# A change to a kernel

A Trainium2 kernel in Tile. Each change is traced through the code before it is run; then its result is given, and at the end why.

## The inputs

From the reference program:

~~~python
D_MODEL = 1024
BATCH = 1
SEQ = 1024
DEPTH = 1
GRID_W = 64
CTX_LEN = 256
EPS = 1e-6
RET_HEADS = 4
RET_QK_DIM = 128
RET_V_DIM = 256
RET_QK_WIDTH = RET_HEADS * RET_QK_DIM
RET_V_WIDTH = RET_HEADS * RET_V_DIM
RET_CHUNK = 128
ROPE_BASE = 10000.0
HY_WIDTH = 512
HY_SHORT = 3
HY_POS_DIM = 33
HY_BANDS = (HY_POS_DIM - 1) // 2
HY_FFN = 64
HY_DECAY_TARGET = 1e-2
HY_FAST_PCT = 0.3
HY_SLOW_PCT = 1.5
N_GROUPS = 4
EXPERTS_PER_GROUP = 8
N_EXPERTS = N_GROUPS * EXPERTS_PER_GROUP
TOP_K = 2
EXPERT_HIDDEN = 512
MOE_BLOCK = 128
IN_WIDTH = 2 * RET_QK_WIDTH + 2 * RET_V_WIDTH + 3 * HY_WIDTH + 2 * D_MODEL
IN_SPLITS = (RET_QK_WIDTH, 2 * RET_QK_WIDTH, 2 * RET_QK_WIDTH + RET_V_WIDTH, 2 * RET_QK_WIDTH + 2 * RET_V_WIDTH, 2 * RET_QK_WIDTH + 2 * RET_V_WIDTH + 3 * HY_WIDTH, 2 * RET_QK_WIDTH + 2 * RET_V_WIDTH + 3 * HY_WIDTH + D_MODEL)
MLA_HEADS = 8
QK_NOPE = 64
QK_ROPE = 32
V_DIM = 64
Q_LORA = 384
KV_LORA = 256
Q_BLOCK = 128
MLA_OUT = MLA_HEADS * V_DIM
def setup_inputs(seed=0):
    out = dict(first_inputs(seed))
    for name, value in second_inputs(seed + 1).items():
        if name != "x":
            out[name + "_2"] = value
    return out
def setup_inputs(seed=0):
    import zlib
    import numpy as np
    out = dict(_drawn_inputs(seed))
    spreads = {}
    factors = {'hy_conv_b': 4.084,
     'hy_ffn_b1': 6.079,
     'hy_ffn_freq': 5.954,
     'hy_ffn_b2': 4.314,
     'router_group_b': 4.868,
     'router_expert_b': 4.748,
     'q_norm_g_2': 8.0,
     'kv_norm_g_2': 4.656,
     'k_k_2': 39.064,
     'k_a_2': 3.049,
     'lnx_g_2': 20.345,
     'lnx_b_2': 44.181,
     'gate_b_2': 6.03,
     'router_group_b_2': 12.191,
     'router_expert_b_2': 16.449,
     'norm_final_g_2': 7.869,
     'norm_ffn_g_2': 5.235}
    for name, (base, spread) in spreads.items():
        noise = np.random.default_rng([zlib.crc32(name.encode()), seed]).standard_normal(out[name].shape)
        drawn = base * np.exp(spread * noise) if base else spread * noise
        out[name] = jnp.asarray(drawn.astype(out[name].dtype))
    for name, factor in factors.items():
        out[name] = (out[name] * factor).astype(out[name].dtype)
    return out
~~~

## The kernel

This version passes the check below. Parts that the changes do not touch are left out, as marked.

~~~python
import math
from contextlib import ExitStack
import numpy as np
import concourse.bass as bass
import concourse.tile as tile
from concourse import mybir
from concourse.masks import make_identity
F32 = mybir.dt.float32
F32R = mybir.dt.float32r
BF = mybir.dt.bfloat16
I32 = mybir.dt.int32
U32 = mybir.dt.uint32
AF = mybir.ActivationFunctionType
OP = mybir.AluOpType
PSUM = bass.MemoryType.PSUM
DRAM = bass.MemoryType.DRAM
P = 128
S = 1024
D = 1024
# ... lines 20 to 23 left out
def dram(t, offset, ap):
    return bass.AP(tensor=t.tensor, offset=t.offset + offset, ap=ap)
class Kern:
    def __init__(self, ctx, tc, I, out, dbg=None):
        self.ctx, self.tc, self.nc, self.I, self.out, self.dbg = ctx, tc, tc.nc, I, out, dbg or {}
        nc = self.nc
        self.const = ctx.enter_context(tc.tile_pool(name="const", bufs=1))
        self.dr = ctx.enter_context(tc.tile_pool(name="dr", bufs=1, space=DRAM))
        self.ident = self.const.tile([P, P], F32, name="ident")
# ... lines 33 to 49 left out
    def load_w(self, pool, parts, kt, raw_bufs=2, bufs=12, half=4, eng=None, tag="", lazy=False, width=512, rpool=None, gain=None):
# ... lines 51 to 62 left out
        def one(i, r):
# ... lines 64 to 115 left out
    def ada_part(self, pool, psum, part, name, bufs=4):
        nc, I = self.nc, self.I
        aw = I["ada_w"][0]
        ps = psum.tile([P, 512], F32, name="pada", tag="pt")
        bias = pool.tile([P, 512], F32, name="ada_bias", bufs=1)
        for r in range(4):
            nc.gpsimd.dma_start(bias[32 * r:32 * r + 2], dram(I["ada_b"], part * 2048 + r * 512, [[0, 2], [1, 512]]))
# ... lines 123 to 133 left out
        for r in range(4):
            nc.vector.tensor_tensor(a[32 * r:32 * r + 2], ps[32 * r:32 * r + 2], bias[32 * r:32 * r + 2], OP.add)
        return a
    def rows_T(self, pool, psum, row, ntile, A, B, hi, lo, name):
# ... lines 138 to 142 left out
        for m in range(ntile):
# ... lines 144 to 147 left out
            if m % g == g - 1:
# ... lines 149 to 152 left out
                for k in range(KT):
                    pt = psum.tile([P, 512], F32, name="ptr", tag="pt")
                    for i in range(g):
                        nc.tensor.transpose(pt[:, i * P:(i + 1) * P], xs[m0 + i][:, k * P:(k + 1) * P], self.ident)
                    sl = slice(m0 * P, (m + 1) * P)
                    t = pool.tile([P, 512], F32, name="tT", bufs=2)
                    nc.scalar.activation(t[:, :g * P], pt[:, :g * P], AF.Identity, scale=A[:, k:k + 1], bias=B[:, k:k + 1])
                    self.split(t[:, :g * P], hi[:, k, sl], lo[:, k, sl], hi_eng=nc.vector,
                               lo_eng=nc.gpsimd if k % 2 else None)
    def loaded_rows(self, pool, src, bufs=6, tag="xrow"):
# ... lines 163 to 167 left out
    def mix1_in(self, exz):
# ... lines 169 to 185 left out
        with tc.tile_pool(name="a1", bufs=2) as pool, tc.tile_pool(name="a1t", bufs=2, space=PSUM) as pst, \
# ... lines 187 to 193 left out
            def features(rp, order, one):
                for b0 in range(0, len(order), 4):
                    fs = order[b0:b0 + 4]
                    parts, i = [], 0
                    while i < 4:
                        n = 1
                        while i + n < 4 and fs[i + n] == fs[i] + n:
# ... lines 201 to 204 left out
                    for j, f in enumerate(fs):
                        js = slice(j * P, (j + 1) * P)
                        dst = one(f)
                        for t2 in range(2):
                            ps = psm.tile([P, 512], F32, name="ps")
                            sl = slice(t2 * 512, (t2 + 1) * 512)
# ... lines 211 to 214 left out
            def gate(f):
                bcol = col["g_b"][:, f:f + 1] if f < 8 else col["bT"][:, f - 8:f - 7]
                to = self.gT[f * P:(f + 1) * P] if f < 8 else self.gates[(f - 20) * P:(f - 19) * P]
                def put(ps, sl):
                    t = t512()
                    nc.scalar.activation(t, ps, AF.Silu if f < 8 else AF.Sigmoid, bias=bcol)
                    nc.gpsimd.dma_start(to[:, sl], t)
                return put
            with tc.tile_pool(name="a1r", bufs=2, side="right") as rp, tc.tile_pool(name="fl", bufs=1, side="right") as fp, \
                    tc.tile_pool(name="flm", bufs=2, space=PSUM) as psf:
                with tc.tile_pool(name="a1x", bufs=2) as xp:
# ... lines 226 to 233 left out
                    for j in range(4):
                        nc.tensor.transpose(pt[:, j * P:(j + 1) * P], a0[:, j * P:(j + 1) * P], self.ident)
# ... lines 236 to 247 left out
            with tc.tile_pool(name="a1v", bufs=2) as rp:
                with tc.tile_pool(name="ad", bufs=1, side="right") as adp, \
                        tc.tile_pool(name="adm", bufs=1, space=PSUM) as adm:
                    with tc.tile_pool(name="a1q", bufs=2, side="right") as qp:
# ... lines 252 to 259 left out
                zp = exz.enter_context(tc.tile_pool(name="hyz", bufs=2, side="right"))
# ... lines 261 to 263 left out
                with tc.tile_pool(name="a1h", bufs=2) as hp:
                    x1f, vf = range(12, 16), range(16, 20)
                    x1 = [None]
                    def hy(f):
# ... lines 268 to 271 left out
                        def put(ps, sl):
                            nc.scalar.activation(ut[:, 1 + sl.start:1 + sl.stop], ps, AF.Identity,
                                                 bias=col["bT"][:, c:c + 1])
# ... lines 275 to 287 left out
                            if f in vf:
# ... lines 289 to 291 left out
                                for par in range(2):
                                    pt = pst.tile([P, 512], F32, name="ptz", tag="pt")
                                    for st in range(4):
                                        nc.tensor.transpose(pt[:, st * P:(st + 1) * P],
                                                            acc[:, 256 * st + par:256 * (st + 1):2], self.ident)
# ... lines 297 to 308 left out
    def qkv(self, wp, rp, qp, pst, psm, AB, hh, hl, t512):
# ... lines 310 to 312 left out
        for blk in (2, 3, 0, 1):
# ... lines 314 to 317 left out
            if blk == 2:
                ch = qp.tile([P, KT, CTX], F32R, name="ch", bufs=1)
                cl = qp.tile([P, KT, CTX], F32R, name="cl", bufs=1)
                with tc.tile_pool(name="a1c", bufs=2, side="right") as xp:
# ... lines 322 to 324 left out
            nc.gpsimd.dma_start(bb, dram(b_in, blk * 512, [[0, P], [1, 512]]))
            for m in range(NT + (2 if blk else 0)):
                H, L, mm_ = (hh, hl, m) if m < NT else (ch, cl, m - NT)
                sl = slice(mm_ * P, (mm_ + 1) * P)
                ps = psm.tile([P, 512], F32, name="ps")
# ... lines 330 to 341 left out
                cosb = rope[:, m, 0, None, :].to_broadcast([P, 4, P])
# ... lines 343 to 347 left out
                for s_ in range(2):
                    for a_ in range(2):
                        nc.gpsimd.tensor_tensor(uv[:, :, a_, s_], tv[:, :, a_, 1 - s_],
                                                sn[:, a_, None, s_].to_broadcast([P, 4, 32]), OP.mult)
# ... lines 352 to 355 left out
                for hd in range(4):
                    nc.tensor.transpose(pt[:, hd * P:(hd + 1) * P], r[:, hd * P:(hd + 1) * P], self.ident)
                rT = t512()
                nc.scalar.activation(rT, pt, AF.Copy)
# ... lines 360 to 366 left out
        nc.vector.tensor_scalar(x, ps, freq, fb, op0=OP.mult, op1=OP.add)
# ... lines 368 to 379 left out
    def filters(self, outer, psm):
        nc, tc, I = self.nc, self.tc, self.I
        filt = outer.tile([P, 8, 1024], F32, name="filt", bufs=1)
        with tc.tile_pool(name="fg", bufs=2, side="right") as pool:
            one = lambda shape, name: pool.tile(shape, F32, name=name, bufs=1)
            w1, w2, w3 = one([33, 64], "fw1"), one([64, 64], "fw2"), one([64, 1024], "fw3")
            cols = one([64, 8], "fcols")
            feats = one([33, S], "feats")
            nc.gpsimd.dma_start(feats, I["k_feats"])
            nc.gpsimd.dma_start(w1, I["hy_ffn_w1"][0])
            for i, n in enumerate(("hy_ffn_freq", "hy_ffn_b1", "hy_ffn_b2")):
                nc.gpsimd.dma_start(cols[:, i:i + 1], dram(I[n], 0, [[1, 64], [1, 1]]))
            nc.gpsimd.dma_start(w2, I["hy_ffn_w2"][0])
            nc.gpsimd.dma_start(w3, I["hy_ffn_w3"][0])
            tcol, delta = one([P, 8], "tcol"), one([P, 512], "delta")
            nc.gpsimd.dma_start(tcol, I["k_tcol"])
            nc.gpsimd.dma_start(delta, dram(I["k_delta"], 0, [[0, P], [1, 512]]))
            for i in (1, 2):
                nc.vector.tensor_tensor(cols[:, 2 + i:3 + i], cols[:, i:i + 1], cols[:, 0:1], OP.mult)
            hid = [one([64, S], f"hid{i}") for i in range(2)]
            for i in range(2):
                for t2 in range(2):
                    sl = slice(t2 * 512, (t2 + 1) * 512)
                    ps = psm.tile([P, 512], F32, name="ps")
                    nc.tensor.matmul(ps[:64], lhsT=(w1, w2)[i], rhs=(feats, hid[0])[i][:, sl], start=True, stop=True)
                    self.sin_of(pool, hid[i][:, sl], ps[:64], cols[:, 0:1], cols[:, 3 + i:4 + i], 64)
            ones = one([P, P], "ones")
            nc.gpsimd.memset(ones, 1.0)
            l1 = [psm.tile([P, 512], F32, name="l1") for d in range(2)]
            for i in range(8):
                dec = pool.tile([P, 512], F32, name="dec")
                nc.scalar.activation(dec, delta, AF.Exp, scale=tcol[:, i:i + 1])
                for d in range(2):
                    dl = slice(d * 512, (d + 1) * 512)
                    ps = psm.tile([P, 512], F32, name="ps")
# ... lines 415 to 419 left out
            inv = one([P, 1024], "inv")
            for d in range(2):
                nc.vector.reciprocal(inv[:, d * 512:(d + 1) * 512], l1[d])
# ... lines 423 to 425 left out
    def filters_f(self, filt, psm):
        nc, tc, I = self.nc, self.tc, self.I
        self.Hf = self.scratch("Hf", [4, 512, 512])
        with tc.tile_pool(name="ff", bufs=2, side="right") as pool:
            one = lambda shape, name: pool.tile(shape, F32, name=name, bufs=1)
            for c in range(2):
                E = one([P, 4, 512], "Eev")
                for par in range(2):
                    w = self.load_w(pool, [I["k_dft"][par * 2 + c]], 4, raw_bufs=3, bufs=2, half=1, tag="f", lazy=True)
                    acc = [psm.tile([P, 512], F32, name=("ps", "l1")[f % 2]) for f in range(4)]
# ... lines 436 to 446 left out
                    for f in range(4):
                        if par == 0:
                            nc.scalar.activation(E[:, f], acc[f], AF.Copy, scale=1.0 / 1024)
# ... lines 450 to 455 left out
    def hyena(self, zp, zh, zl, raws, exz, exm):
# ... lines 457 to 460 left out
        with tc.tile_pool(name="hyd", bufs=1) as pool, tc.tile_pool(name="hyp", bufs=1) as pp, tc.tile_pool(name="hym", bufs=8, space=PSUM) as psm:
            mats = {}
            psum = lambda: psm.tile([P, 512], F32, name="ps")
# ... lines 464 to 473 left out
            with tc.tile_pool(name="hye", bufs=1) as ep:
                T = lambda: ep.tile([P, 512], F32, name="hyt512", bufs=7)
                for fg in ((0, 1), (2,), (3,)):
# ... lines 477 to 486 left out
                    for f in fg:
# ... lines 488 to 493 left out
                        for c in range(2):
                            e = T()
                            nc.scalar.activation(e, EO[f][c], AF.Copy)
# ... lines 497 to 521 left out
            self.wr = exm.enter_context(tc.tile_pool(name="wr", bufs=2, side="right"))
            op_ = exo.enter_context(tc.tile_pool(name="hyo", bufs=2, side="right"))
# ... lines 524 to 536 left out
            for c in range(4):
                nc.scalar.activation(y1[:, c], ps1[c], AF.Copy)
# ... lines 539 to 555 left out
    def log_sigmoid(self, pool, out, x, n):
        nc = self.nc
        T = lambda nm: pool.tile([P, n], F32, name=nm, bufs=1)
        y, d, s2, p = T("ls_y"), T("ls_d"), T("ls_s2"), T("ls_p")
        nc.scalar.activation(y, x, AF.Abs)
        nc.scalar.activation(y, y, AF.Exp, scale=-1.0)
        nc.vector.tensor_scalar(d, y, 2.0, None, op0=OP.add)
        nc.vector.reciprocal(d, d)
# ... lines 564 to 572 left out
    def decays(self, cp, tp):
        nc, I = self.nc, self.I
        ks = 128.0 ** -0.5
        T = lambda shape, name, dt=F32: tp.tile(shape, dt, name=name)
        dl, lg = T([P, 8], "dl"), T([P, 8], "lg")
        nc.gpsimd.dma_start(dl, dram(I["ret_decay_logit"], 0, [[0, P], [1, 8]]))
# ... lines 579 to 599 left out
        nc.scalar.activation(gc, lg, AF.Exp, scale=128.0)
        Dm = cp.tile([P, 4, P], F32, name="Dm")
        dq = cp.tile([P, 8, P], F32, name="dq")
        for h in range(4):
            nc.vector.tensor_scalar(Dm[:, h], dpos, lg[:, h:h + 1], None, op0=OP.mult)
            nc.vector.scalar_tensor_tensor(Dm[:, h], dneg, lg[:, 4 + h:5 + h], Dm[:, h], op0=OP.mult, op1=OP.add)
            nc.scalar.activation(dq[:, h], rowf, AF.Exp, scale=lg[:, h:h + 1])
            nc.scalar.activation(dq[:, 4 + h], rowb, AF.Exp, scale=lg[:, 4 + h:5 + h])
# ... lines 608 to 610 left out
    def retention(self, pst):
# ... lines 612 to 614 left out
        with tc.tile_pool(name="rtc", bufs=1, side="right") as cp:
            with tc.tile_pool(name="rts", bufs=1, side="right") as tp:
                dk, gc, dq, Dm = self.decays(cp, tp)
            with tc.tile_pool(name="rt", bufs=1, side="right") as pool, \
                    tc.tile_pool(name="rtm", bufs=1, space=PSUM) as psm:
                for h in range(4):
# ... lines 621 to 631 left out
                    def decayed(d, k):
                        kd = pool.tile([P, 4, P], F32, name="kd", bufs=2)[:, :k.shape[1]]
                        nc.scalar.activation(kd, k, AF.Copy, scale=dk[:, 4 * d + h:4 * d + h + 1])
# ... lines 635 to 659 left out
                    for c0 in range(0, NC, 4):
                        qd = pool.tile([P, 2, 4, P], F32, name="qd")
                        for d in range(2):
                            nc.gpsimd.tensor_tensor(qd[:, d], qT[:, c0 * P:(c0 + 4) * P].rearrange("p (c i) -> p c i", c=4),
                                                    dq[:, 4 * d + h, None, :].to_broadcast([P, 4, P]), OP.mult)
# ... lines 665 to 669 left out
                        nc.vector.tensor_tensor(A, pa, Dm[:, h, None, :].to_broadcast([P, 4, P]), OP.mult)
# ... lines 671 to 681 left out
                    for t2 in range(2):
                        cs, sl = slice(4 * t2, 4 * t2 + 4), slice(t2 * 512, (t2 + 1) * 512)
                        nc.gpsimd.tensor_tensor(o[:, cs], o[:, cs], ss[:, 1, cs, None].to_broadcast([P, 4, 256]), OP.mult)
                        for v in range(2):
# ... lines 686 to 689 left out
                            for c in range(4):
                                nc.tensor.transpose(pt[:, c * P:(c + 1) * P], o[:, 4 * t2 + c, v * P:(v + 1) * P], self.ident)
                            nc.vector.tensor_tensor(g, g, pt, OP.mult)
                            nc.gpsimd.dma_start(self.rgT[f * P:(f + 1) * P, sl], g)
    def merge(self, wp, rpool, psm, gates, projs, mixed, tanh=False, order=(0, 1), bufs=12, late=False):
        nc = self.nc
        for b0 in range(0, KT, 4):
            ws = []
            def acts(k0, H, L, src, t2):
                if b0 == 0 and src is not None:
                    sl = slice(t2 * 512, (t2 + 1) * 512)
# ... lines 701 to 721 left out
            for t2 in range(2):
                sl = slice(t2 * 512, (t2 + 1) * 512)
# ... lines 724 to 726 left out
                        ps = psm.tile([P, 512], F32, name="ps")
# ... lines 728 to 739 left out
    def mix1(self, exp):
        nc, tc, I = self.nc, self.tc, self.I
        wr = self.wr
        with tc.tile_pool(name="mx", bufs=1, side="right") as mp:
            mixed = mp.tile([P, KT, S], F32, name="mixed")
            with tc.tile_pool(name="mw", bufs=2) as wp, tc.tile_pool(name="mwm", bufs=8, space=PSUM) as psm, \
                    tc.tile_pool(name="mg", bufs=1) as gp, tc.tile_pool(name="mh", bufs=1) as hp:
                hl = [[p.tile([P, kt, S], F32R, name=nm + x) for x in "hl"] for p, nm, kt in ((gp, "rg", 8), (hp, "hy", 4))]
# ... lines 748 to 751 left out
    def early(self, ex, wr, n, **kw):
        pe = ex.enter_context(self.tc.tile_pool(name="pe" + kw.get("side", ""), bufs=n, **kw))
# ... lines 754 to 788 left out
                    ps = psm.tile([P, 512], F32, name="ps")
# ... lines 790 to 805 left out
    def scales1(self, pool):
        nc, I = self.nc, self.I
        def row(dst, src):
            nc.gpsimd.dma_start(dst, dram(src, 0, [[0, P], [1, D]]))
            return dst
        one = lambda name: pool.tile([P, D], F32, name=name, bufs=1)
        gt1, sh2 = (row(one(n), self.ada[0, 2 * i:]) for i, n in enumerate(("gt1", "sh2")))
        sc2, self.gt2 = (row(t, self.ada[1, 2 * i:]) for i, t in enumerate((pool.tile([P, D], F32, name="t"), self.const.tile([P, D], F32, name="gt2"))))
        g2 = row(one("g2"), I["norm2_g"])
        nc.vector.scalar_tensor_tensor(g2, sc2, 1.0, g2, op0=OP.add, op1=OP.mult)
        return gt1, g2, sh2
    def scales2(self, pool):
        g2 = pool.tile([P, D], F32, name="g2", bufs=1)
        self.nc.gpsimd.dma_start(g2, dram(self.I["norm_ffn_g_2"], 0, [[0, P], [1, D]]))
        return None, g2, None
    def router_weights(self, pool, sfx):
# ... lines 822 to 824 left out
        for c0, n, nm in ((0, 4, "group"), (4, 32, "expert")):
            nc.gpsimd.dma_start(rw[:, :, c0:c0 + n], I[f"router_{nm}_w{sfx}"][0].rearrange("(k p) n -> p k n", p=P))
            nc.gpsimd.dma_start(rb[:, c0:c0 + n], dram(I[f"router_{nm}_b{sfx}"], 0, [[0, P], [1, n]]))
        return rw, rb
    def logits(self, pool, pst, psm, x, rw):
        nc = self.nc
        xT = pool.tile([P, KT, P], F32, name="uT")
        for h in range(2):
            pt = pst.tile([P, 512], F32, name="pt")
            for k in range(4):
                nc.tensor.transpose(pt[:, k * P:(k + 1) * P], x[:, (4 * h + k) * P:(4 * h + k + 1) * P], self.ident)
            nc.scalar.activation(xT[:, 4 * h:4 * h + 4], pt.rearrange("p (k t) -> p k t", k=4), AF.Copy)
# ... lines 837 to 840 left out
    def router(self, pool, pst, psm, g2, sh2, sfx):
# ... lines 842 to 846 left out
        for k in range(KT):
            nc.tensor.transpose(pc[:, k:k + 1], g2[0:1, k * P:(k + 1) * P], self.ident[0:1, 0:1])
        gc = pool.tile([P, KT], F32, name="gc", bufs=1)
        nc.vector.tensor_copy(gc, pc[:, :KT])
        nc.vector.tensor_tensor(rw, rw, gc[:, :, None].to_broadcast([P, KT, 36]), OP.mult)
# ... lines 852 to 864 left out
    def first_zero(self, pool, hot, d, iota64, n, nm):
        nc = self.nc
        c = pool.tile([P, NT, n], F32, name=nm + "_c", bufs=1)
        i = pool.tile([P, NT], F32, name=nm + "_i", bufs=1)
        at = iota64[:, None, :n].to_broadcast([P, NT, n])
        nc.vector.scalar_tensor_tensor(c, d, 0.0, at, op0=OP.is_equal, op1=OP.mult)
        nc.vector.tensor_reduce(i, c, axis=mybir.AxisListType.X, op=OP.min)
        nc.vector.tensor_tensor(hot, at, i[:, :, None].to_broadcast([P, NT, n]), OP.is_equal)
    def below(self, pool, d, x, n, nm):
        mx = pool.tile([P, NT], F32, name=nm + "_m", bufs=1)
        self.nc.vector.tensor_reduce(mx, x, axis=mybir.AxisListType.X, op=OP.max)
        self.nc.vector.tensor_tensor(d, x, mx[:, :, None].to_broadcast([P, NT, n]), OP.subtract)
    def softmax(self, pool, out, d, n, nm):
        nc = self.nc
        z = pool.tile([P, NT], F32, name=nm + "_z", bufs=1)
        nc.scalar.activation(out, d, AF.Exp)
        nc.vector.tensor_reduce(z, out, axis=mybir.AxisListType.X, op=OP.add)
        nc.vector.reciprocal(z, z)
        nc.vector.tensor_tensor(out, out, z[:, :, None].to_broadcast([P, NT, n]), OP.mult)
# ... lines 884 to 910 left out
    def route(self, pool, psm, sfx, first, twin):
        nc = self.nc
        AX = mybir.AxisListType.X
        T = lambda s, k, dt=F32: pool.tile(s, dt, name="r_" + k, bufs=1)
# ... lines 915 to 919 left out
        gd, gh, gp, pst = T([P, NT, 4], "gd"), T([P, NT, 4], "gh"), T([P, NT, 4], "gp"), T([P, NT], "pst")
# ... lines 921 to 923 left out
        nc.vector.tensor_tensor(se, L[:, :, 4:36].rearrange("p m (g e) -> p m g e", g=4),
                                gh[:, :, :, None].to_broadcast([P, NT, 4, 8]), OP.mult)
# ... lines 926 to 929 left out
        for k in range(2):
            self.first_zero(pool, eh[:, k], d[k], iota64, 8, "r_ef")
            nc.vector.tensor_tensor(hot[:, k], gh[:, :, :, None].to_broadcast([P, NT, 4, 8]),
                                    eh[:, k, :, None, :].to_broadcast([P, NT, 4, 8]), OP.mult)
# ... lines 934 to 940 left out
        tot, pr = psm.tile([P, 512], F32, name="ps"), psm.tile([P, 512], F32, name="ps")
# ... lines 942 to 948 left out
        nc.vector.tensor_tensor(cmp, tot[:, :32, None].to_broadcast([P, 32, 7]),
                                over[:, None].to_broadcast([P, 32, 7]), OP.is_gt)
# ... lines 951 to 980 left out
        wide = lambda x: x[:, None].to_broadcast([P, NT, 32])
# ... lines 982 to 986 left out
        def picked(name, per, scale, op, by):
            big, x, out = T([P, 2, NT, 32], "big"), T([P, 2, NT], name), T([P, 2, NT], name + "i", I32)
            nc.vector.tensor_tensor(big, hv, per[:, None].to_broadcast([P, 2, NT, 32]), OP.mult)
            nc.vector.tensor_reduce(x, big, axis=AX, op=OP.add)
            nc.vector.tensor_scalar(out, x, scale, None, op0=OP.mult)
# ... lines 992 to 997 left out
        for k in range(2):
            ks = slice(k * NT, (k + 1) * NT)
            nc.vector.tensor_tensor(sh[:, ks], iota[:, None].to_broadcast([P, NT, P]),
                                    slot[:, ks, None].to_broadcast([P, NT, P]), OP.is_equal)
            nc.vector.tensor_tensor(h48[:, ks], iota[:, None, :NB].to_broadcast([P, NT, NB]),
                                    blk[:, ks, None].to_broadcast([P, NT, NB]), OP.is_equal)
            nc.vector.tensor_tensor(bt[:, k, :, 0], h48[:, ks], m8[:, :, None].to_broadcast([P, NT, NB]), OP.mult)
# ... lines 1005 to 1007 left out
        ps = psm.tile([P, 512], F32, name="ps")
# ... lines 1009 to 1012 left out
        nc.scalar.activation(fr[:, 1], ps[:, NB:2 * NB], AF.Copy)
# ... lines 1014 to 1017 left out
        pc = psm.tile([P, 512], F32, name="ps")
        if twin:
            nc.vector.scalar_tensor_tensor(oi[:, 0], place, part, num, op0=OP.is_equal, op1=OP.mult)
            nc.vector.tensor_reduce(col[:, 0:1], oi[:, 0], axis=AX, op=OP.add)
            nc.tensor.transpose(pc[0:1, 0:P], col[:, 0:1], self.ident)
# ... lines 1023 to 1026 left out
        nc.tensor.transpose(pc[0:1, P:2 * P], col[:, 1:2], self.ident)
# ... lines 1028 to 1030 left out
        nc.vector.tensor_reduce(pst, gp, axis=AX, op=OP.max)
# ... lines 1032 to 1034 left out
        nc.vector.tensor_tensor(te, eh, ep[:, None].to_broadcast([P, 2, NT, 8]), OP.mult)
        nc.vector.tensor_reduce(top, te, axis=AX, op=OP.add)
        nc.vector.tensor_tensor(den, top[:, 0], top[:, 1], OP.add)
        nc.vector.reciprocal(den, den)
        nc.vector.tensor_tensor(den, den, pst, OP.mult)
        nc.vector.tensor_tensor(wgt, top, den[:, None].to_broadcast([P, 2, NT]), OP.mult)
        w3, bw = T([P, 3, 2, NT], "w3", BF), T([P, 2, NT, 3, NB], "bt", BF)
        for j in range(3):
# ... lines 1043 to 1045 left out
            for k in range(2):
                nc.vector.tensor_tensor(bw[:, k, :, j], h48[:, k * NT:(k + 1) * NT],
                                        w3[:, j, k, :, None].to_broadcast([P, NT, NB]), OP.mult)
        ps = psm.tile([P, 512], F32, name="ps")
# ... lines 1050 to 1053 left out
    def expert_rows(self, pool, pst, ids):
# ... lines 1055 to 1059 left out
        for h in range(2):
            pt = pst.tile([P, 512], F32, name="pt")
            for k in range(4):
                nc.tensor.transpose(pt[:, k * P:(k + 1) * P], xg[:, (4 * h + k) * P:(4 * h + k + 1) * P], self.ident)
# ... lines 1064 to 1066 left out
    def expert(self, pool, wpool, pst, psm, blocks, dst, H, w13, w2, gt, engs=(None,) * 3, end=False):
        nc = self.nc
        hk = H // P
        def hidden(hp):
# ... lines 1071 to 1075 left out
            for k in range(hk):
                nc.tensor.transpose(pt[:, k * P:(k + 1) * P], s[:, k * P:(k + 1) * P], self.ident)
# ... lines 1078 to 1097 left out
        for (sh, sl), (_, ids, wgt) in zip(hid, blocks):
            y = pool.tile([P, D], F32, name="y", bufs=3)
            for b in range(2):
                bs = slice(b * 512, (b + 1) * 512)
                py = psm.tile([P, 512], F32, name="py", bufs=2)
# ... lines 1103 to 1108 left out
                nc.scalar.activation(y[:, bs], py, AF.Copy, scale=wgt)
# ... lines 1110 to 1143 left out
    def moe(self, sfx, H, gt, dst, first, twins, wside, rside):
# ... lines 1145 to 1147 left out
        with tc.tile_pool(name="mw" + sfx, bufs=1, side=wside) as wpool:
            with tc.tile_pool(name="mr" + sfx, bufs=1, side=rside) as rp, \
                    tc.tile_pool(name="mrm" + sfx, bufs=4, space=PSUM) as psm:
                idx, wsl, lst = self.route(rp, psm, sfx, first, len(twins))
            with tc.tile_pool(name="me" + sfx, bufs=2) as pool, tc.tile_pool(name="met" + sfx, bufs=2, space=PSUM) as pst, \
# ... lines 1153 to 1160 left out
                one = list(range(first)) + list(range(first + len(twins), 32))
                turns = []
                for t in range(32):
                    j = twins.index(t) if t in twins else None
                    turns.append([one.pop(0)] if j is None else [first + j, 32 + j])
# ... lines 1166 to 1191 left out
    def gain_row(self, pool, name):
        g = pool.tile([P, D], F32, name="gain", bufs=1)
        self.nc.gpsimd.dma_start(g, dram(self.I[name], 0, [[0, P], [1, D]]))
        return g
    def mix2(self, exm, exp):
        nc, tc, I = self.nc, self.tc, self.I
        wr = exm.enter_context(tc.tile_pool(name="wr2", bufs=2, side="right"))
        with tc.tile_pool(name="nx", bufs=1) as mp:
            mixed = mp.tile([P, KT, S], F32, name="mixed")
            with tc.tile_pool(name="nr", bufs=1, side="right") as rp, tc.tile_pool(name="nw", bufs=2, side="right") as wp, \
                    tc.tile_pool(name="ng", bufs=1) as gp, tc.tile_pool(name="nwm", bufs=6, space=PSUM) as psm:
                (rh, rl), (oh, ol) = [[p.tile([P, 4, S], F32R, name=nm + x) for x in "hl"] for nm, p in (("r", rp), ("o", gp))]
                self.merge(wp, wr, psm, self.gates2, [(I["w_br_rwkv_2"][0], 4, rh, rl, self.rwT),
                                                      (I["w_br_mla_2"][0], 4, oh, ol, self.oT)],
                           mixed, tanh=True, order=(1, 0), bufs=8, late=True)
            self.early(exp, wr, 4, side="right")
            self.out_proj(mixed, self.raw, I["w_out_2"][0], self.x2, self.x3, self.scales2, "_2")
    def body(self):
# ... lines 1210 to 1213 left out
        self.moe("", 512, self.gt2, self.x1, 2, (8, 15, 22), "left", "right")
# ... lines 1215 to 1219 left out
        self.moe("_2", 256, None, self.x3, 0, (), "right", "left")
# ... lines 1221 to 1229 left out
    def rows2(self, pool, psum, hi, lo):
        nc = self.nc
        g = self.gt2
        nc.sync.dma_start(g, dram(self.I["final_norm_g"], 0, [[0, P], [1, D]]))
        for m in range(NT):
# ... lines 1235 to 1247 left out
            nc.vector.tensor_scalar(dg, self.ident, ss[:, 3:4], None, op0=OP.mult)
# ... lines 1249 to 1255 left out
    def mix2_in(self, ex, exm):
# ... lines 1257 to 1264 left out
        with tc.tile_pool(name="c1", bufs=2) as pool:
            hh = pool.tile([P, KT, S], F32R, name="hh", bufs=1)
            hl = pool.tile([P, KT, S], F32R, name="hl", bufs=1)
            with tc.tile_pool(name="c1t", bufs=2, space=PSUM) as pst, tc.tile_pool(name="c1m", bufs=4, space=PSUM) as psm:
                col = self.col2
                with tc.tile_pool(name="c1w", bufs=2) as wp:
# ... lines 1271 to 1275 left out
                    with tc.tile_pool(name="c1q", bufs=2) as qp:
                        rope = qp.tile([P, NT, 2, 32], F32, name="rope2", bufs=1)
                        nc.gpsimd.dma_start(rope, I["k_rope2"].rearrange("(m p) a d -> p m a d", p=P))
                        def rot(dst, src, m, nh, w):
                            d_, s_ = dst[:, :, w - 32:], src
                            tmp = qp.tile([P, 8, 32], F32, name="rtmp")[:, :nh]
                            nc.vector.tensor_tensor(tmp[:, :, 0:16], s_[:, :, 16:32],
                                                    rope[:, m, None, 1, 0:16].to_broadcast([P, nh, 16]), OP.mult)
                            nc.vector.tensor_tensor(tmp[:, :, 16:32], s_[:, :, 0:16],
                                                    rope[:, m, None, 1, 16:32].to_broadcast([P, nh, 16]), OP.mult)
                            nc.vector.tensor_tensor(d_, s_, rope[:, m, None, 0].to_broadcast([P, nh, 32]), OP.mult)
# ... lines 1287 to 1290 left out
                        for blk in range(2):
# ... lines 1292 to 1298 left out
                            for m in range(NT):
                                sl = slice(m * P, (m + 1) * P)
                                ps = psm.tile([P, 512], F32, name="ps")
# ... lines 1302 to 1310 left out
                                if m % 4 == 3:
# ... lines 1312 to 1316 left out
                                    for k in range(n):
                                        pt = pst.tile([P, 512], F32, name="ptz", tag="pt")
                                        for i in range(4):
                                            nc.tensor.transpose(pt[:, i * P:(i + 1) * P], zz[m - 3 + i][:, k * P:(k + 1) * P],
                                                                self.ident)
                                        t = t512()
                                        nc.scalar.activation(t, pt, AF.Copy, scale=gain[:, k:k + 1])
                                        self.split(t, H[:, k, ts], L[:, k, ts])
                        wuq = [self.load_w(wp, [I["w_uq_2"][0][:, b * 384:(b + 1) * 384]], 3, bufs=10, half=2) for b in range(2)]
                        for m in range(NT):
                            sl = slice(m * P, (m + 1) * P)
                            q = qp.tile([P, 8, 96], F32, name="qk")
                            for b in range(2):
                                ps = psm.tile([P, 512], F32, name="ps")
# ... lines 1331 to 1334 left out
                                nc.scalar.activation(qb[:, :, :64], pv[:, :, :64], AF.Copy)
# ... lines 1336 to 1338 left out
                        for m in range(NT):
# ... lines 1340 to 1342 left out
                            for b in range(2):
                                ps = psm.tile([P, 512], F32, name="ps")
# ... lines 1345 to 1347 left out
                                nc.scalar.activation(kk[:, 4 * b:4 * b + 4, :64], pv[:, :, :64], AF.Copy)
                                nc.scalar.activation(vv[:, 4 * b:4 * b + 4], pv[:, :, 64:], AF.Copy)
                            nc.vector.tensor_copy(kk[:, :, 64:], krope[:, m, None].to_broadcast([P, 8, 32]))
# ... lines 1351 to 1356 left out
            self.ri = ex.enter_context(tc.tile_pool(name="ri", bufs=1, side="right"))
# ... lines 1358 to 1366 left out
    def feat_in(self, wp, psm, hh, hl, fs, width=4):
        nc, tc, I, col = self.nc, self.tc, self.I, self.col2
        w_in = I["w_in_2"][0]
        with ExitStack() as ex:
# ... lines 1371 to 1380 left out
            while i0 < len(fs):
                n = 1
                while n < width and i0 + n < len(fs) and fs[i0 + n] == fs[i0] + n:
# ... lines 1384 to 1387 left out
                for j in range(n):
# ... lines 1389 to 1394 left out
                    for t2 in range(2):
                        ps = psm.tile([P, 512], F32, name="ps")
                        sl = slice(t2 * 512, (t2 + 1) * 512)
                        for k in range(KT):
                            self.mm3(ps, wh[k][:, js], wl[k][:, js], hh[:, k, sl], hl[:, k, sl], k == 0, k == KT - 1)
                        if rk:
                            nc.scalar.activation(zt[:, 1 + t2 * 512:1 + (t2 + 1) * 512], ps, AF.Copy)
                        else:
                            t = fp.tile([P, 512], F32, name="t512", bufs=3)
                            nc.scalar.activation(t, ps, AF.Tanh, scale=0.5, bias=gb[:, f - 15:f - 14])
# ... lines 1405 to 1413 left out
    def mla_values(self, pool):
        nc = self.nc
        self.oT = self.scratch("oT", [512, S])
        self.psum2 = self.scratch("psum2", [8, 2, 2, 512])
        V = pool.tile([P, NT, 8, 129], F32R, name="V", bufs=1)
        one = pool.tile([P, NT, 8], F32, name="vone", bufs=1)
        nc.vector.memset(one, 1.0)
        nc.vector.tensor_copy(V[:, :, :, 64], one)
        for m in range(0, NT, 2):
            v = pool.tile([P, 1024], F32, name="v", bufs=2).rearrange("p (m c) -> p m c", m=2)
            nc.sync.dma_start(v, self.vN2[m * P:(m + 2) * P].rearrange("(m p) c -> p m c", p=P))
            v = v.rearrange("p m (h d) -> p m h d", h=8)
            self.split(v, V[:, m:m + 2, :, 0:64], V[:, m:m + 2, :, 65:129])
        return V
    def mla_head(self, pool, pst, h, out):
        nc = self.nc
        src, hs = {}, slice(h * 96, (h + 1) * 96)
# ... lines 1431 to 1442 stand in the diff
                pt = pst.tile([P, 512], F32, name="pt")
                for i in range(4):
                    nc.tensor.transpose(pt[:96, i * P:(i + 1) * P], src[nm][:, 4 * t2 + i], self.ident)
                sl = slice(t2 * 512, (t2 + 1) * 512)
                self.split(pt[:96], out[nm][0][:96, sl], out[nm][1][:, sl])
                yield
        mx = pool.tile([P, 3, NT], F32, name="mx")
        for m in range(NT):
            for b in range(2):
                ps = pst.tile([P, 512], F32, name="pt")
                nc.tensor.matmul(ps, lhsT=out["q"][0][:96, m * P:(m + 1) * P], rhs=out["k"][0][:96, b * 512:(b + 1) * 512],
                                 start=True, stop=True)
                nc.vector.tensor_reduce(mx[:, b, m:m + 1], ps, axis=mybir.AxisListType.X, op=OP.max)
            yield
        nc.vector.tensor_tensor(mx[:, 2], mx[:, 0], mx[:, 1], OP.max)
        for t2 in range(2):
            pt = pst.tile([P, 512], F32, name="pt")
            for i in range(4):
                nc.tensor.matmul(pt[96:97, i * P:(i + 1) * P], lhsT=mx[:, 2, 4 * t2 + i:4 * t2 + i + 1], rhs=self.ident,
                                 start=True, stop=True, tile_position=(0, 96))
            nc.scalar.activation(out["q"][0][96:97, t2 * 512:(t2 + 1) * 512], pt[96:97], AF.Copy, scale=-1.0)
            yield
# ... lines 1465 to 1471 stand in the diff
            (kh, kl), (qh, ql) = T["k"], T["q"]
            T = {}
            nx = self.mla_head(pool, pst, h + 1, T) if h < 7 else iter(())
            todo = []
            def av(t2, po, k, ph, pl):
                vh, vl = V[:, k, h, 0:65], V[:, k, h, 65:129]
                nc.tensor.matmul(po[:65], lhsT=vh, rhs=ph, start=(k == 0), stop=False)
# ... lines 1479 to 1496 stand in the diff
                for k in range(NT):
                    ks = slice(k * P, (k + 1) * P)
                    ps = pss.tile([P, 512], F32, name="ps")
                    nc.tensor.matmul(ps, lhsT=kh[:, ks], rhs=qh[:, sl], start=True, stop=False)
                    nc.tensor.matmul(ps, lhsT=kh[:96, ks], rhs=ql[:, sl], start=False, stop=False)
                    nc.tensor.matmul(ps, lhsT=kl[:, ks], rhs=qh[:96, sl], start=False, stop=True)
                    p = pool.tile([P, 512], F32, name="p", bufs=3)
                    nc.scalar.activation(p, ps, AF.Exp, scale=scale)
                    ph = pool.tile([P, 512], F32R, name="ph", bufs=3)
# ... lines 1506 to 1511 stand in the diff
            for a in todo:
# ... lines 1513 to 1518 stand in the diff
        self.vs = self.scratch("vs", [16, P, 4, 64])
        self.load_hsel(pool)
        ks = []
        for p in range(4):
            k = pool.tile([P, S], F32, name="kk", bufs=4)
            nc.sync.dma_start(k, self.rkk[1, p * P:(p + 1) * P])
            ks.append(k)
        for t2 in range(2):
            sl = slice(t2 * 512, (t2 + 1) * 512)
            pv = psm.tile([P, 512], F32, name="pk", tag="pt")
            for p in range(4):
                sq = pool.tile([P, 512], F32, name="sq")
                nc.scalar.activation(sq, ks[p][:, sl], AF.Square, scale=col["k_k"][:, p:p + 1])
# ... lines 1532 to 1535 left out
            nc.vector.reciprocal(nr, nr)
# ... lines 1537 to 1542 left out
        for p in range(4):
# ... lines 1544 to 1548 left out
            for w0_ in range(0, 17, 4):
                nw = min(4, 17 - w0_)
                pt = psm.tile([P, 4, P], F32, name="pk", tag="pt")
                for i in range(nw):
                    nc.tensor.transpose(pt[:, i], v[:, (w0_ + i) * 64:(w0_ + i) * 64 + P], self.ident)
                ne = min(nw, 16 - w0_)
                if ne > 0:
                    nc.scalar.activation(vt[64:, w0_:w0_ + ne], pt[64:, :ne, 0:64], AF.Copy)
# ... lines 1557 to 1559 left out
    def rwkv_prep(self, pool, psm, psg):
# ... lines 1561 to 1574 left out
        one = lambda shape, name: pool.tile(shape, F32, name=name, bufs=1)
        tri, gm = one([P, 2, P], "tri"), one([P, 2, P], "gm")
        nc.gpsimd.dma_start(tri, I["k_tri"])
        nc.gpsimd.dma_start(gm, I["k_gmask"])
        half = one([P, 12], "half")
        nc.vector.tensor_scalar(half[:, 0:8], col["a0"], 0.5, None, op0=OP.mult)
        nc.vector.tensor_scalar(half[:, 8:12], col["k_a"], 0.5, None, op0=OP.mult)
        aup, ad = one([P, 512], "aup"), one([P, S], "ad")
        nc.sync.dma_start(aup, I["a_up_2"][0].rearrange("d r c -> (d r) c"))
        nc.sync.dma_start(ad, self.zs[1664:1792])
        for d in range(2):
# ... lines 1586 to 1592 left out
            for p, q in [(p, 2 * half + i) for half in (range(2) if d == 0 else (1, 0)) for p in range(4) for i in range(2)]:
# ... lines 1594 to 1603 left out
                T = lambda nm, n=2: pool.tile([P, Q], F32, name=nm, bufs=n)
# ... lines 1605 to 1607 left out
                ps = psm.tile([P, 512], F32, name="ps")
                nc.tensor.matmul(ps[:, :Q], lhsT=aup[dr, pr], rhs=ad[dr, qs], start=True, stop=True)
                nc.scalar.activation(a, ps[:, :Q], AF.Tanh, scale=0.5, bias=half[:, 4 * d + p:4 * d + p + 1])
                sig = pool.tile([P, 2, P], F32, name="sig")
                ps = psm.tile([P, 512], F32, name="ps")
# ... lines 1613 to 1615 left out
                nc.scalar.activation(sig, ps[:, :Q].rearrange("p (i c) -> p i c", i=2), AF.Tanh, scale=0.5)
# ... lines 1617 to 1624 left out
                pc = psm.tile([P, 512], F32, name="ps")
# ... lines 1626 to 1628 left out
                nc.scalar.activation(en, pc[:, :Q], AF.Exp, scale=-1.0)
# ... lines 1630 to 1650 left out
                for x in range(2):
                    nc.vector.tensor_tensor(G[x], pg[x], gm[:, d, None, :].to_broadcast([P, NC, P]), OP.mult)
# ... lines 1653 to 1657 left out
                nc.sync.dma_start(dram(self.lm[d], m0 * 4096, [[64, P], [8 * 4096, NC], [1, 64]]), G[0][:, :, 0:64])
                bs = pool.tile([P, NC, P], F32, name="bs")
                nc.gpsimd.tensor_tensor(bs, ab[:, :, 128:256], self.dcs[:, d, cq, p:p + 1].to_broadcast([P, NC, P]),
                                        OP.mult)
                pt = psg.tile([P, NC, P], F32, name="pg")
                for c in range(NC):
                    nc.tensor.transpose(pt[:, c], bs[:, c], self.ident)
                bk = pool.tile([P, NC, P], F32, name="bkn")
                nc.scalar.activation(bk, pt, AF.Copy)
# ... lines 1667 to 1688 left out
    def rwkv_inverse2(self, pool, psum, d, tags, groups):
# ... lines 1690 to 1692 left out
        for g in groups:
# ... lines 1694 to 1696 left out
            nc.sync.dma_start(Z, dram(self.zm[d], g * 16 * 8192, [[64, P], [8192, 16], [1, 64]]))
            for h in range(2):
                nc.sync.dma_start(ZT[64 * h + b1:64 * h + b1 + 32],
                                    dram(self.zt[d], (g * 32 + h) * 1024, [[32, 32], [2048, 16], [1, 32]]))
            r1, r2 = [[slice(64 * h + b, 64 * h + b + 32) for h in range(2)] for b in (b1, b2)]
            c2 = slice(b2, b2 + 32)
            for lhs, l, rhs, r, rows, out, where in ((Z, c2, ZT, slice(0, 32), r1, r2, A),
# ... lines 1704 to 1709 left out
                nc.scalar.activation(where[out[0]], ps[out[0]], AF.Copy)
# ... lines 1711 to 1713 left out
    def rwkv_scan(self, pool, psc):
        nc, tc, I = self.nc, self.tc, self.I
        self.yd = [self.scratch(f"yd{i}", [512, S]) for i in range(2)]
        T8 = lambda nm, n=2: pool.tile([P, 2, 4, 64], F32, name=nm, bufs=n)
        PS = lambda nm: psc.tile([P, 2, 4, 64], F32, name=nm, tag="pa", bufs=1)
# ... lines 1719 to 1723 left out
        for i in range(16):
# ... lines 1725 to 1742 left out
            for d, c in enumerate(cs):
                for h in range(2):
                    nc.gpsimd.tensor_tensor(Wd[hs[h], d], W[hs[h], d, :, h],
                                            self.dcs[hs[h], d, c, :, None].to_broadcast([64, 4, 64]), OP.mult)
# ... lines 1747 to 1752 left out
            py = psc.tile([P, 2, 4, 64], F32, name="py", bufs=1)
# ... lines 1754 to 1760 left out
            nc.scalar.activation(W[hs[0], :, :, 0], pu[hs[0]], AF.Copy)
# ... lines 1762 to 1768 left out
            for d, j, h in DJH:
                mm(py[hs[h], d, j], lhsT=W[hs[h], d, j, h], rhs=gb[hs[h], d, j], start=False, stop=(d == 1 and j == 3),
                   tile_position=pos(h, h))
            y = T8("y", 1)
            nc.scalar.activation(y, py, AF.Copy)
            for d, c in enumerate(cs):
                nc.sync.dma_start(self.yd[d][:, c * 64:(c + 1) * 64].rearrange("(p q) t -> q p t", p=4), y[:, d])
            W = Wn
            yield
    def mixers2(self, ex):
# ... lines 1779 to 1785 stand in the diff
                psc = ps(exc, "rsc", 1)
                for i, _ in enumerate(self.rwkv_scan(p1, psc)):
                    if i == 6:
                        self.rwkv_inverse(self.ri, 1, slice(0, 64))
                        self.rwkv_inverse2(self.ri, psc, 1, ("pa", "py"), (1, 0))
                for _ in range(4):
# ... lines 1792 to 1798 stand in the diff
                    pass
    def rwkv_pre(self, pool, psm):
        nc, I = self.nc, self.I
        gd = pool.tile([P, S], F32, name="gd", bufs=1)
        gup = pool.tile([P, 512], F32, name="gup", bufs=1)
        bones = pool.tile([P, P], F32, name="bones", bufs=1)
        nc.gpsimd.dma_start(bones, self.I["k_bones"])
        self.load_hsel(pool)
        nc.sync.dma_start(gd, self.zs[1792:1920])
        nc.sync.dma_start(gup, I["g_up_2"][0])
        nc.scalar.activation(gd, gd, AF.Tanh, scale=0.5)
        nc.vector.tensor_scalar(gd, gd, 0.5, 0.5, op0=OP.mult, op1=OP.add)
        pre = {}
        for t2 in range(2):
            for p in range(4):
                sl, pr = slice(t2 * 512, (t2 + 1) * 512), slice(p * P, (p + 1) * P)
# ... lines 1815 to 1819 left out
                ps = psm.tile([P, 512], F32, name="ps")
# ... lines 1821 to 1823 left out
                ps = psm.tile([P, 512], F32, name="ps")
                nc.tensor.matmul(ps, lhsT=gup[:, pr], rhs=gd[:, sl], start=True, stop=True)
                g = pool.tile([P, 512], F32, name="g", bufs=8)
                nc.scalar.activation(g, ps, AF.Copy)
                pre[t2, p] = bo, g
        return pre
    def rwkv_out(self, pool, psm, pre):
# ... lines 1831 to 1833 left out
        for t2 in range(2):
            sl = slice(t2 * 512, (t2 + 1) * 512)
# ... lines 1836 to 1840 left out
                ps = psm.tile([P, 512], F32, name="ps")
# ... lines 1842 to 1852 left out
            for p in range(4):
                pr = slice(p * P, (p + 1) * P)
                y, (bo, g) = yc[p], pre[t2, p]
                ps = psm.tile([P, 512], F32, name="ps")
                self.head_spread(ps, p, rs)
                nc.vector.tensor_tensor(y, y, ps, OP.mult)
                nc.scalar.activation(y, y, AF.Identity, scale=col["lnx_g"][:, p:p + 1], bias=col["lnx_b"][:, p:p + 1])
# ... lines 1860 to 1870 left out
        self.nc.tensor.matmul(ps, lhsT=self.hsel[r, P + 32:], rhs=x[r], start=True, stop=True, tile_position=(32 * p, 0))
# ... lines 1872 to 1935 left out
~~~

## The check

Each version is built for the chip and then run in the instruction-level simulator with its race detector on. The run must end, and the outputs must be finite and agree with the reference within bounds. A version can fail by a data race, a semaphore race, a deadlock, NaN or inf, wrong values, a read of memory that it has not written, or a refusal by the build. The simulator fills memory that was never written with NaN and refuses most reads of bytes that still belong to an earlier tile. Tile gives a tile its slot at its first write; tiles of one tag take their slots in the order in which the code first writes them, while other ready work may be reordered; a deadlock over slots is found when the kernel is built. The race detector takes semaphore waits and drains, with what follows from them, as order. Queue order serves between TensorE's matmuls and transposes, except in the row-tile case below; on another engine it does not order a compute instruction's write after an earlier compute instruction's read, whatever the distance. It also counts as data races, when nothing orders them, two engines on one PSUM bank and 32-partition quadrant, reads included; two matmuls from different row tiles of one tiling mode into one bank and quadrant; and two Pool instructions in which different Q7 cores both read or both write the same 16 partitions, the cores being counted from each operand's start partition. A wait on an engine's compute instruction covers its earlier compute instructions. Most reads of SBUF or PSUM bytes last written under another tensor's name are refused, padding included.

## Change 1, to the kernel above

~~~diff
--- before.py
+++ after.py
@@ -1431,12 +1431,12 @@
         for nm, dsrc in (("k", self.KN), ("q", self.qN)):
             src[nm] = pool.tile([P, NT, 96], F32, name="src" + nm)
             nc.sync.dma_start(src[nm], dsrc[:, hs].rearrange("(m p) d -> p m d", p=P))
-            out[nm] = pool.tile([97, S], F32R, name=nm + "h"), pool.tile([96, S], F32R, name=nm + "l")
-        one = pool.tile([P, S], F32, name="one", bufs=1)
-        if h == 0:
-            nc.gpsimd.memset(one[96:97], 1.0)
-            self.one = one
-        nc.scalar.activation(out["k"][0][96:97], self.one[96:97], AF.Copy)
+            if h < 2:
+                self.heads[h][nm] = [pool.tile([96 + x, S], F32R, name=f"{nm}{x}{h}", bufs=1) for x in (1, 0)]
+            out[nm] = self.heads[h % 2][nm]
+        if h < 2:
+            nc.scalar.activation(out["k"][0][96:97].rearrange("p (a b) -> p a b", a=8),
+                                 self.ident[96:97, None, :].to_broadcast([1, 8, P]), AF.Identity, scale=0.0, bias=1.0)
         yield
         for nm in "kq":
             for t2 in range(2):
@@ -1465,7 +1465,7 @@
     def mla(self, pool, V, pss, pst, pso):
         nc = self.nc
         scale = 96.0 ** -0.5
-        T = {}
+        T, self.later, self.heads = {}, [], ({}, {})
         for _ in self.mla_head(pool, pst, 0, T):
             pass
         for h in range(8):
@@ -1479,18 +1479,21 @@
                 nc.tensor.matmul(po[:64], lhsT=vl, rhs=ph, start=False, stop=False)
                 nc.tensor.matmul(po[:65], lhsT=vh, rhs=pl, start=False, stop=(k == NT - 1))
                 if k == NT - 1:
-                    o = pool.tile([65, 512], F32, name="o")
+                    o = pool.tile([65, 512], F32, name="o", bufs=3)
                     nc.scalar.activation(o, po[:65], AF.Copy)
                     z = self.psum2[h, t2]
                     nc.sync.dma_start(z[0:1], o[64:65])
                     r = pool.tile([P, 2, 4], F32, name="zr")
                     nc.sync.dma_start(r[:, 0], z[0].rearrange("(p m) -> p m", p=P))
-                    nc.vector.reciprocal(r[:, 1], r[:, 0])
-                    nc.sync.dma_start(z[1].rearrange("(p m) -> p m", p=P), r[:, 1])
                     zb = pool.tile([64, 512], F32, name="zb")
-                    nc.sync.dma_start(zb, dram(z[1], 0, [[0, 64], [1, 512]]))
-                    nc.gpsimd.tensor_tensor(o[:64], o[:64], zb, OP.mult)
-                    nc.gpsimd.dma_start(self.oT[h * 64:(h + 1) * 64, t2 * 512:(t2 + 1) * 512], o[:64])
+                    def inverse():
+                        nc.vector.reciprocal(r[:, 1], r[:, 0])
+                        nc.sync.dma_start(z[1].rearrange("(p m) -> p m", p=P), r[:, 1])
+                        nc.sync.dma_start(zb, dram(z[1], 0, [[0, 64], [1, 512]]))
+                    def scaled():
+                        nc.gpsimd.tensor_tensor(o[:64], o[:64], zb, OP.mult)
+                        nc.gpsimd.dma_start(self.oT[h * 64:(h + 1) * 64, t2 * 512:(t2 + 1) * 512], o[:64])
+                    self.later += [[6, inverse], [12, scaled]]
             for t2 in range(2):
                 po = pso.tile([P, 512], F32, name="po")
                 sl = slice(t2 * 512, (t2 + 1) * 512)
@@ -1506,6 +1509,10 @@
                     pl = pool.tile([P, 512], F32R, name="pl", bufs=3)
                     self.split(p, ph, pl)
                     next(nx, None)
+                    for x in self.later:
+                        x[0] -= 1
+                    while self.later and self.later[0][0] <= 0:
+                        self.later.pop(0)[1]()
                     todo.append((t2, po, k, ph, pl))
                     if len(todo) > 1:
                         av(*todo.pop(0))
@@ -1513,6 +1520,9 @@
                 av(*a)
             for _ in nx:
                 pass
+            if h == 7:
+                for x in self.later:
+                    x[1]()
             yield
     def rwkv_keys(self, pool, psm):
         nc, col = self.nc, self.col2
@@ -1779,7 +1789,7 @@
         tc = self.tc
         ps = lambda c, nm, n, **kw: c.enter_context(tc.tile_pool(name=nm, bufs=n, space=PSUM, **kw))
         with tc.tile_pool(name="ml", bufs=2) as p2, ExitStack() as exs:
-            pst, pso, pss = ps(exs, "mlt", 2, side="right"), ps(exs, "mlo", 2), ps(exs, "mls", 2)
+            pst, pso, pss = ps(exs, "mlt", 1, side="right"), ps(exs, "mlo", 2), ps(exs, "mls", 2)
             V = self.mla_values(p2)
             mla = self.mla(p2, V, pss, pst, pso)
             with tc.tile_pool(name="rs", bufs=2) as p1, ExitStack() as exc:
@@ -1792,7 +1802,7 @@
                     next(mla)
             ex.close()
             with tc.tile_pool(name="ro", bufs=2, side="right") as p1, ExitStack() as exc:
-                psc = ps(exc, "rom", 1)
+                psc = ps(exc, "rom", 2)
                 pre = self.rwkv_pre(p1, psc)
                 self.rwkv_out(p1, psc, pre)
                 for _ in mla:
~~~

### Trace

1. The hunks in order.
- `mla_head` setup: the "kh/kl/qh/ql" tiles and the "one" tile go. Named tiles `k1h`, `k0h`, `q1h`, `q0h` (bufs=1, made for h 0 and 1) are kept in `self.heads` and picked by `h % 2`. Row 96 of k comes from an `Identity` activation over `self.ident`.
- `mla`: `self.later` and `self.heads` are initialised.
- `av`: "o" gets bufs=3; the reciprocal, the two DMAs around it, the multiply and the `oT` store move into closures `inverse` and `scaled`, queued with counts 6 and 12.
- k loop: counts fall by one per trip and due closures run.
- End of head 7: leftovers run.
- `mixers2`: pool "mlt" 2 to 1 banks.
- `mixers2`: pool "rom" 1 to 2 bufs.

2. Persistent head tiles. Is `heads[h % 2]` overwritten while in use? During head h, `nx = self.mla_head(pool, pst, h + 1, T)` fills the other parity. The tiles of parity h are rewritten by `mla_head(h + 2)`, traced during head h+1, after all head-h score matmuls are traced. Tile tracks write-after-read by tile history, so the overwrite waits. Names are distinct (`k10`, `k00`, `k11`, `k01`, and the same for q). Bytes: eight tiles of 4 KiB is 32 KiB, as four tags times two slots of 4 KiB were; "one" frees 4 KiB and "o" adds 2 KiB. Space shrinks.

3. Row 96 of k. The activation computes 0·ident + 1 = 1 for [1, 8, 128], 1024 elements, from partition 96 to partition 96. Input and output start in one quadrant and `ident` is finite. It is written for h = 0 and 1 only; later splits write `out[nm][0][:96, sl]`, so row 96 of k survives. Row 96 of q is rewritten each head by the -max copy. The row holds ones for every head.

4. PSUM banks. The MLA pools now take 1 + 2 + 2 = 5 rather than 6. In the "rom" phase the printed requests of `rwkv_pre` and `rwkv_out` use name "ps", thus 2 bufs and 7 banks. Some lines of `rwkv_out` are left out, so further tags are not visible. With one "pt" slot, each tile is written, evacuated and released before the next is first written, so there is no cycle.

5. When do the closures run? `todo` lags by one: `av` for (t2=0, k=7) runs in the trip (t2=1, k=0), after that trip's decrement. It queues counts 6 and 12. Trips (1,1) to (1,7) give seven decrements: `inverse` runs at (1,6), and `scaled` is left with 5 at the end of the head. `av` for (t2=1, k=7) runs in `for a in todo:` and queues another 6 and 12. In head h+1, trips (0,0) to (0,4) bring the first `scaled` to 0, so it runs at (0,4) of head h+1. The second `inverse` runs at (0,5), and the second `scaled` after twelve trips, at (1,3) of head h+1. For the middle head 3, both `scaled` calls therefore run while the loop is at head 4.

6. Slots under that delay. A new "o" appears every 8 trips and lives 12, so at most two are live against 3 slots. "zr" lives 6 trips and "zb" from +6 to +12, against 2 slots each. The popping order is monotone: after seven trips the list holds [5, scaled], then [6, inverse], [12, scaled], so due items are always at the head. At head 7 the leftovers run in the order scaled(0), inverse(1), scaled(1). No slot cycle arises.

7. Do the closures see the right values? `o`, `r`, `z`, `zb` and the parameter `t2` belong to one call of `av`, so each closure has its own. `z = self.psum2[h, t2]` is evaluated inside `av` during the right head. `inverse` is therefore sound. `scaled` also names `h`: `self.oT[h * 64:(h + 1) * 64, t2 * 512:(t2 + 1) * 512]`. Here `h` is neither a parameter nor a local of `av`; it is the variable of `for h in range(8):` in the generator `mla`, shared by all closures and looked up at the call.

8. Following that. Head 0's two results are stored when `h` is 1, into `oT[64:128]`. Head 1's go to `oT[128:192]`, head 3's to rows 256 to 319, head 6's to rows 448 to 511. Head 7's last three closures run under `if h == 7:` with `h` still 7, also into rows 448 to 511, after head 6's stores at (0,4) and (1,3) of head 7. These overlapping stores are tracked by Tile as write-after-write on one tile, so they are ordered.

9. What is left in `oT[0:64]`? The only store to `oT` in the printed code is in `scaled`, and it never runs with `h` equal to 0: the earliest call is at (0,4) of head 1. `self.oT = self.scratch("oT", [512, S])` is DRAM scratch; its helper is in lines left out, and no initialisation is printed. `mix2` then merges `(I["w_br_mla_2"][0], 4, oh, ol, self.oT)`, four tiles of 128 rows, thus all 512 rows, the unwritten 64 included.

10. The effect. The unwritten rows carry the simulator's NaN fill. They are loaded by DMA, split into the `oh`/`ol` operands and contracted by the MLA branch matmul. The contraction runs over all 512 rows, so every output column picks up NaN, which goes on to `mixed` and the output. Were those bytes finite, the shifted heads would still give wrong values. The Trainium skill does not say what DRAM holds before a first write; the check states NaN.

11. Weighing. The late lookup of `h` in `scaled` is certain on every schedule: rows 0 to 63 of `oT` are never written and heads 0 to 6 land one head too low. No build refusal, slot cycle or race was found in the printed lines. The first sign should be non-finite data from the unwritten rows; a report of it as an unwritten read or as wrong values is less likely.

Verdict before the run: it produces NaN or inf (chance of passing: 3 in 100).

### Result

The version produced NaN or inf.

~~~text
NonfiniteError: oT_22663 has 32768 nan elements, 12.5%
~~~

## Trying a fix

Steps 7 to 9 found this: `scaled` looks up `h` late, leaving `oT[0:64]` unwritten. The 32768 NaNs are 64 rows by 512 columns, 12.5% of 512 by 512, so likely one half-width read. A repair can bind `h` when `av` queues the closure.

~~~diff
--- before.py
+++ after.py
@@ -1491,5 +1491,5 @@
                         nc.sync.dma_start(z[1].rearrange("(p m) -> p m", p=P), r[:, 1])
                         nc.sync.dma_start(zb, dram(z[1], 0, [[0, 64], [1, 512]]))
-                    def scaled():
+                    def scaled(h=h):
                         nc.gpsimd.tensor_tensor(o[:64], o[:64], zb, OP.mult)
                         nc.gpsimd.dma_start(self.oT[h * 64:(h + 1) * 64, t2 * 512:(t2 + 1) * 512], o[:64])
~~~

The default is evaluated inside `av`, which runs only during its own head, so the sixteen stores cover all 512 rows and both column halves of `oT` once each. `inverse` names no `h`, and the call without arguments still works. No tile, count or order changes. The remaining risk is a fault that the NaN hid, such as values from the reused head tiles; steps 2, 3 and 6 speak against it. Chance of passing: 91 in 100.

The patched version passed the check.

The pass confirms the late lookup as the fault: binding `h` cures it, adds no order and gives up no part of the change or its overlap. The patched version was not run on a chip. The cause's half-width read was a guess at left-out lines, marked as likely. The run covers the change as a whole, so the "mlt" and "rom" hunks are not proven alone. The printed code shows no other place to mend.

## Why change 1 failed

The rule is Python's: a free name in a closure is looked up when the closure is called, and every closure made over the loop `for h in range(8):` shares its one `h`. The code alone decides it, on every schedule. Before the change the store stood inline in `av`, which runs during its own head, so the lookup and the right head fell together.

A chip would be harmed too (not run): heads 0 to 6 land 64 rows too far down, whatever the scratch holds.

The trace in hindsight. The forecast was right. Steps 7 to 9 decided it, and the recount in step 5 holds. Step 1 puts the two moved DMAs around the reciprocal; in the code both follow it. In step 6 the "o" tiles come 7 and 9 trips apart in turn, 8 only on average, and still at most two are live. Step 10 carries NaN on into `mixed`; the message already names `oT`, so that later path was likely not reached. Step 4 rested partly on left-out lines of `rwkv_pre` and `rwkv_out`, and step 9 on the unseen `scratch` helper; the NaN in `oT` settles the second. The patched version passed with the kept head tiles, the `Identity` ones row, the single "mlt" bank and the two "rom" bufs unchanged, so together these raise nothing in the check. The runs showed no second fault.

To carry over. When work is moved into a closure that runs some loop trips later, check for each name it uses whether it is local to the call that made it or a variable of the enclosing loop, which by then may hold a later value.
